# A change to a kernel

A Trainium2 kernel in raw Bass. Each change is traced through the code before it is run; then its result is given, and at the end why.

## The inputs

From the reference program:

~~~python
D_MODEL = 1024
BATCH = 1
SEQ = 256
DEPTH = 1
EPS = 1e-6
NEG_INF = -1e30
DN_HEADS = 4
DN_DK = 128
DN_DV = 128
DN_KEY_W = DN_HEADS * DN_DK
DN_VAL_W = DN_HEADS * DN_DV
DN_CONV = 4
DN_CHUNK = 64
N_DIR = 2
DA_GROUPS = ((128, 1), (512, 4), (2048, 16))
DA_HEADS = 4
DA_HD = 128
DA_W = len(DA_GROUPS) * DA_HEADS * DA_HD
RP_BUCKETS = 32
RP_MAX_DIST = 1024
PEER_HEADS = 8
PEER_NKEYS = 128
PEER_QDIM = 256
PEER_TOPK = 16
PEER_EXPERTS = PEER_NKEYS * PEER_NKEYS
PEER_TOKEN_BLOCK = 128
IN_WIDTHS = (DN_KEY_W, DN_KEY_W, DN_VAL_W, DN_VAL_W, N_DIR * DN_HEADS, N_DIR * DN_HEADS,
             DA_W, DA_W, DA_W, D_MODEL, D_MODEL)
DEPTH_2 = 2
N_MIXERS = 2
N_NSA_LAYERS = (DEPTH_2 + 1) // 2
N_HGRN_LAYERS = DEPTH_2 // 2
NSA_HEADS = 16
NSA_KV_GROUPS = 4
NSA_GROUP_SIZE = NSA_HEADS // NSA_KV_GROUPS
NSA_HEAD_DIM = D_MODEL // NSA_HEADS
NSA_Q_DIM = NSA_HEADS * NSA_HEAD_DIM
NSA_KV_DIM = NSA_KV_GROUPS * NSA_HEAD_DIM
CMP_BLOCK = 32
CMP_STRIDE = 16
SEL_BLOCK = 64
def setup_inputs(seed=0):
    out = dict(first_inputs(seed))
    for name, value in second_inputs(seed + 1).items():
        if name != "x":
            out[name + "_2"] = value
    return out
def setup_inputs(seed=0):
    import zlib
    import numpy as np
    out = dict(_drawn_inputs(seed))
    spreads = {}
    factors = {'dn_out_norm': 3.255,
     'ada_b_2': 3.428,
     'norm_g_2': 6.272,
     'nsa_q_gain_2': 8.0,
     'nsa_k_gain_2': 8.0,
     'nsa_cmp_pe_2': 8.0,
     'hgrn_lower_bounds_2': 8.0,
     'hgrn_out_gain_2': 8.0}
    for name, (base, spread) in spreads.items():
        noise = np.random.default_rng([zlib.crc32(name.encode()), seed]).standard_normal(out[name].shape)
        drawn = base * np.exp(spread * noise) if base else spread * noise
        out[name] = jnp.asarray(drawn.astype(out[name].dtype))
    for name, factor in factors.items():
        out[name] = (out[name] * factor).astype(out[name].dtype)
    return out
~~~

## The kernel

This version passes the check below. Parts that the changes do not touch are left out, as marked.

~~~python
from contextlib import ExitStack
import numpy as np
import concourse.bass as bass
from concourse import mybir
from concourse.alu_op_type import AluOpType as ALU
F32 = mybir.dt.float32
BF16 = mybir.dt.bfloat16
U32 = mybir.dt.uint32
F32R = mybir.dt.float32r
ACT = mybir.ActivationFunctionType
AX = mybir.AxisListType
P = 128
T = 256
NT = T // P
D = 1024
KD = D // P
# ... lines 17 to 19 left out
SLOTS = 3
SLOTW = KD * 512
C_ID, C_FLIP, C_ONES, C_UP, C_LO = (i * P for i in range(5))
# ... lines 23 to 25 left out
C_EPS = C_LL + LEVELS * P
C_IOTA = C_EPS + 1
# ... lines 28 to 50 left out
    cst = np.zeros((P, C_ALL), np.float32)
# ... lines 52 to 58 left out
        pair = (p[:, None] // (2 * b) == p[None, :] // (2 * b))
# ... lines 60 to 68 left out
    for g, (side, step) in enumerate(DILATIONS):
# ... lines 70 to 78 left out
    def link(ins):
        count[0] += 1
        ins.then_inc(sem, 1)
        eng.wait_ge(sem, count[0])
# ... lines 83 to 97 left out
        self.plan = []
        self.issued = 0
        self.taken = 0
# ... lines 101 to 106 left out
    def load(self, sp, upto):
        for n in range(self.issued, min(upto, len(self.plan))):
            if n >= SLOTS:
                sp.wait_ge(self.used, n - SLOTS + 1)
            src, k, width = self.plan[n]
            sp.dma_start(self.view(n, k, width), src).then_inc(self.loaded[n % SLOTS], 16)
            self.issued = n + 1
    def take(self, pe):
        n = self.taken
        self.taken = n + 1
        pe.wait_ge(self.loaded[n % SLOTS], 16 * (n // SLOTS + 1))
        _, k, width = self.plan[n]
        return self.view(n, k, width)
    def free(self, pe, made, n):
        pe.wait_ge(made, n)
        pe.sem_inc(self.used, 1)
class Stage:
    number = 0
    def __init__(self, S, name):
        Stage.number += 1
        self.S, self.nc, self.name, self.ctx, self.sems = S, S.nc, f"{name}{Stage.number}", ExitStack(), []
    def sb(self, name, shape, dt=F32):
        return self.ctx.enter_context(self.nc.sbuf_tensor(f"{self.name}_{name}", shape, dt))
    def sem(self, name):
        s = self.nc.alloc_semaphore(f"{self.name}_{name}")
        self.sems.append(s)
        return s
    def __enter__(self):
        return self
    def __exit__(self, kind, value, trace):
        if kind is None:
            if self.sems:
                self.nc.clear_and_free_semaphores(self.sems)
                self.nc.all_engine_barrier()
            self.ctx.close()
# ... lines 142 to 159 left out
        turned, made, copied, filled, stored = (st.sem(n) for n in (
            "turned", "vectors_made", "copied", "ones_row", "vectors_stored"))
# ... lines 162 to 213 left out
class Conditioning:
    def __init__(self, S, st, which, banks, column_bank):
        self.S, self.which, self.banks, self.cb = S, which, banks, column_bank
        self.row = st.sb("ada_row", [P, 2, P])
        self.made, self.moved, self.turned, self.taken = (st.sem(n) for n in (
            "ada_row_made", "ada_row_moved", "ada_row_turned", "ada_columns_taken"))
        self.stored = [st.sem(f"ada_gate_stored{i}") for i in range(2)]
    @staticmethod
    def plan(S, n):
        for c in range(6):
            S.w.add(S.dram["ada_w_2"][n // 2, n % 2][:, c * 512:(c + 1) * 512], 512)
    def tensor(self, pe, first=0, end=None):
        S, nc = self.S, self.S.nc
        first_of_group = S.cst[:, C_ID:C_ID + P].rearrange("p (g s) -> p g s", g=4)[:, :, 0]
        def turn(i, c):
# ... lines 229 to 249 left out
    def scalar(self, act, first=0, end=None):
        S = self.S
        total = 6 * len(self.which)
        for i in range(first, total if end is None else end):
            n, c = self.which[i // 6], i % 6
            act.wait_ge(self.made, i + 1)
            if i >= 2 and (i - 2) % 6 < 4:
                act.wait_ge(self.turned, (i - 2) // 6 * 4 + (i - 2) % 6 + 1)
            elif i >= 2:
                act.wait_ge(self.stored[i % 2], 16 * ((i - 2) // 6 + 1))
            act.activation(self.row[:, i % 2, :], S.ps[:, self.banks[i % 2], 0:P], ACT.Copy).then_inc(self.moved, 1)
            if c >= 4:
                act.wait_ge(self.moved, i + 1)
                act.dma_start(S.gate_rows[n, (c - 4) * 512:(c - 3) * 512].rearrange("(g n) -> g n", g=4),
                              self.row[0:97:32, i % 2, :]).then_inc(self.stored[i % 2], 16)
            if c == 4:
                act.wait_ge(self.turned, 4 * (i // 6 + 1))
                act.activation(S.ada_cols[:, n, :], S.ps[:, self.cb, 0:16], ACT.Copy).then_inc(self.taken, 1)
        if end in (None, total):
            for q in self.stored:
                act.wait_ge(q, 16 * len(self.which))
def condition(S, n):
    with Stage(S, "ada") as st:
        work = Conditioning(S, st, (n,), (0, 1), 2)
        with S.nc.Block() as block:
            @block.sync
            def _(sp):
                S.w.load(sp, S.w.taken + 6 + SLOTS)
            @block.scalar
            def _(act):
                work.scalar(act)
# ... lines 281 to 287 stand in the diff
        sq = st.sb("square", [P, D])
        ss = st.sb("sumsq", [P, NT])
        rs = st.sb("rstd", [P, NT])
        gr = st.sb("gain_row", [P, D])
        mod = st.sb("shift_scale", [P, 2 * KD])
        gate_in = st.sem("gate_in")
        shift = None
        if ada is not None:
# ... lines 296 to 301 stand in the diff
                if token_gain is not None:
                    sp.dma_start(gr[:, :], token_gain.partition_broadcast(P)).then_inc(row_in, 16)
# ... lines 304 to 310 stand in the diff
                    if a:
                        act.wait_ge(summed, a)
# ... lines 313 to 318 stand in the diff
                if ada is not None:
                    link(nc.vector.tensor_tensor(mod[:, :], S.ada_cols[:, ada, :], S.col[:, COL_ADA + ada * 24:COL_ADA + ada * 24 + 2 * KD], ALU.add))
                    link(nc.vector.tensor_scalar(gain, gain, 1.0, None, ALU.add))
                    link(nc.vector.tensor_tensor(gain, gain, S.col[:, COL_NG + ada * KD:COL_NG + (ada + 1) * KD], ALU.mult))
                dve.wait_ge(summed, NT)
                nc.vector.tensor_scalar(ss[:, :], ss[:, :], 1.0 / D, EPS, ALU.mult, ALU.add).then_inc(meaned, 1)
# ... lines 325 to 328 left out
                if token_gain is not None:
                    dve.wait_ge(row_in, 16)
                    dve.wait_ge(scaled, NT)
                    for a in range(NT):
                        nc.vector.tensor_tensor(keep[:, a, :], xn[:, a, :], gr[:, :], ALU.mult).then_inc(moved, 1)
                if turn:
                    for a in range(NT):
                        for half in range(2):
# ... lines 337 to 341 left out
                            if shift is None:
                                nc.vector.tensor_tensor(dst, src, g, ALU.mult).then_inc(moved, 1)
                            else:
                                s = shift[:, 4 * half:4 * half + 4].rearrange("p (k o) -> p k o", o=1).to_broadcast(wide)
                                link(nc.vector.tensor_tensor(dst, src, g, ALU.mult))
                                nc.vector.tensor_tensor(dst, dst, s, ALU.add).then_inc(moved, 1)
                if ada is not None:
                    dve.wait_ge(row_in, 16)
                    dve.wait_ge(gate_in, 16)
# ... lines 351 to 356 stand in the diff
                        for k in range(KD):
                            last = nc.tensor.transpose(S.ps[:, 2 * a + k // 4, (k % 4) * P:(k % 4 + 1) * P],
                                                       xn[:, a, k * P:(k + 1) * P], S.cst[:, C_ID:C_ID + P])
                            if k % 4 == 3:
                                last.then_inc(turned, 1)
def project(S, lhs, units, on_act=(), on_dve=(), pads=()):
# ... lines 363 to 366 left out
    with Stage(S, "project") as st:
# ... lines 368 to 371 left out
        made, act_moved, dve_moved, chain, padded = (st.sem(n) for n in ("made", "act_moved", "dve_moved", "chain", "padded"))
# ... lines 373 to 384 left out
        with nc.Block() as block:
# ... lines 386 to 389 left out
            def _(pe):
# ... lines 391 to 393 left out
                def free():
                    nonlocal used
                    if used and with_parts:
                        pe.wait_ge(made, used)
                        if b == 1:
                            pe.sem_inc(S.w.used, 1)
                        pe.sem_inc(spent, 1)
                    elif used:
                        S.w.free(pe, made, used)
                    used = 0
# ... lines 404 to 413 left out
                for u in units:
# ... lines 415 to 418 left out
                    fresh = w is None
# ... lines 420 to 461 left out
            def _(dve):
# ... lines 463 to 465 left out
                def split_block(b):
# ... lines 467 to 469 left out
                    dve.wait_ge(S.w.loaded[n % SLOTS], 16 * (n // SLOTS + 1))
                    if b >= 3:
                        dve.wait_ge(spent, b - 1)
                    for h in range(2):
                        part = half(h, k * width)
                        high_part(nc, high[:, part], w[:, part]).then_inc(masked, 1)
                        dve.wait_ge(masked, 2 * b + h - 1)
                        low_part(nc.vector, low[:, part], w[:, part], high[:, part]).then_inc(split_made, 1)
# ... lines 478 to 494 left out
def copy_units(dests):
    def mover(dst, act):
        def move(eng, bank, link):
            n = dst.free_size()
            src = bank[:, 0:n]
            if len(dst.shape) == 3:
                src = src.rearrange("p (a b) -> p a b", a=dst.shape[1])
            return eng.activation(dst, src, ACT.Copy) if act else eng.tensor_copy(dst, src)
        return move
    on_act = {i: mover(d, True) for i, d in enumerate(dests) if i % 2 == 0}
    on_dve = {i: mover(d, False) for i, d in enumerate(dests) if i % 2 == 1}
    return on_act, on_dve
NH = 4
HD = 128
def plan_mix(S):
    w_in = S.dram["w_in"][0]
    for c in range(4):
# ... lines 512 to 517 stand in the diff
    S.w.add(S.dram["w_branch_da"][0], 1024)
    for c in range(4):
        S.w.add(w_in[:, 6672 + c * 512:6672 + (c + 1) * 512], 512)
    for c in range(2):
        S.w.add(S.dram["w_out"][0][:, c * 512:(c + 1) * 512], 512)
def deltanet_inputs(S, x, z, ab, q, k, v):
    nc = S.nc
    with Stage(S, "conv") as st:
        y = st.sb("convolved", [P, 12, T])
        sq = st.sb("squares", [P, 8, T])
        chain, convolved, activated, squared, summed, rooted, inverted = (st.sem(n) for n in (
            "chain", "convolved", "activated", "squared", "summed", "rooted", "inverted"))
        norm = S.ps[:, 0:4, :].rearrange("p b (h t) -> p (b h) t", h=2)
        work = Conditioning(S, st, (0,), (4, 5), 6)
        with nc.Block() as block:
# ... lines 533 to 536 left out
            def _(dve):
# ... lines 538 to 554 left out
                for half, dst in ((0, q), (1, k)):
                    dve.wait_ge(rooted, half + 1)
                    part = sq[:, 4 * half:4 * half + 4, :]
# ... lines 558 to 587 left out
def deltanet(S, ab, q, k, v, o):
# ... lines 589 to 592 left out
    with Stage(S, "delta") as st:
# ... lines 594 to 610 left out
        lt = st.sb("lmat", [P, 4, NH, P])
        tm = st.sb("inverse", [P, 4, NH, P])
# ... lines 613 to 618 stand in the diff
                 "sig", "state_rows", "pool_chain", "sigb", "gexp", "g_rows")
        s = {n: st.sem(n) for n in names}
# ... lines 621 to 628 left out
        with nc.Block() as block:
            @block.sync
# ... lines 631 to 637 stand in the diff
                act.wait_ge(s["chain"], 1)
                link(act.activation(scr[:, 0, :], tmp[:, :, :].rearrange("p a c -> p (a c)"), ACT.Abs))
                link(act.activation(scr[:, 0, :], scr[:, 0, :], ACT.Exp, scale=-1.0))
                link(act.activation(scr[:, 1, :], scr[:, 0, :], ACT.Ln, bias=S.cst[:, C_ONES:C_ONES + 1]))
                act.wait_ge(s["in_ab"], 32)
# ... lines 643 to 653 stand in the diff
                    act.wait_ge(s["rows_read"], n + 1)
                    act.activation(dec[:, n, :, :], dec[:, n, :, :], ACT.Exp).then_inc(s["gexp"], 1)
                for n in range(4 * LEVELS):
# ... lines 657 to 659 left out
                    act.activation(pr[:, n % 2, :, :], bank(n % 2), ACT.Copy).then_inc(s["prod_read"], 1)
            @block.vector
            def _(dve):
# ... lines 663 to 687 left out
                nc.vector.tensor_tensor(dg[:, :, :, :], last_g[:, :, :, :], gc[:, :, :, :], ALU.subtract).then_inc(s["g_rows"], 1)
# ... lines 689 to 691 left out
                for n in range(4):
                    dve.wait_ge(s["turned"], n + 1)
                    dst = (kt if n < 2 else vt)[:, n % 2, :, :]
                    nc.vector.tensor_copy(dst, bank(4 + n % 2)).then_inc(s["turned_read"], 1)
# ... lines 696 to 712 left out
                for level in range(LEVELS):
                    for n, (r, a) in enumerate(GROUPS):
# ... lines 715 to 717 left out
                        nc.vector.tensor_tensor(tm[:, n, :, :], tm[:, n, :, :], bank(b), ALU.subtract).then_inc(s["upd_read"], 1)
                        nc.vector.tensor_tensor(tt[:, n, :, :], tt[:, n, :, :], bank(b + 1), ALU.subtract).then_inc(s["upd_read"], 1)
# ... lines 720 to 739 left out
                for r, n in enumerate(SECOND):
                    dve.wait_ge(s["s_made"], r + 3)
                    nc.vector.tensor_tensor(dec[:, n, :, :], dec[:, n, :, :], bank(6 + r), ALU.subtract).then_inc(s["s_read"], 1)
                for a in range(NT):
                    dve.wait_ge(s["o_made"], a + 1)
                    nc.vector.tensor_copy(o[:, a, :, :], bank(a)).then_inc(s["turned_read"], 1)
# ... lines 746 to 754 left out
                        nc.gpsimd.tensor_tensor(mk[:, i % 2, :, :], lt[:, n, :, :], wide(S.cst[:, c:c + P]), ALU.mult).then_inc(s["masked"], 1)
            @block.tensor
# ... lines 757 to 762 stand in the diff
                    mm(S.ps[:, 6, r * 8:r * 8 + 8], tri, g[:, r, :, :].rearrange("p a h -> p (a h)")).then_inc(s["gcum_made"], 1)
                for n, (r, a) in enumerate(GROUPS):
# ... lines 765 to 770 stand in the diff
                    a = n % 2
                    for h in range(NH):
                        src = (k if n < 2 else v)[:, h, a * P:(a + 1) * P]
                        last = nc.tensor.transpose(bank(4 + n % 2)[:, h, :], src, S.cst[:, C_ID:C_ID + P])
# ... lines 775 to 800 left out
                def second(i):
# ... lines 802 to 850 left out
def head_norm_gate_turn(S, o, z, gain, nh, dst):
    nc = S.nc
    with Stage(S, "headnorm") as st:
# ... lines 854 to 856 left out
        gain_in, squared, summed, rooted, ready, turned, moved, chain = (st.sem(n) for n in (
# ... lines 858 to 905 left out
        scored, maxed, exped, turned, copied, valued, normed, chain, flipped, moved = (st.sem(n) for n in (
            "scored", "maxed", "exped", "turned", "copied", "valued", "normed", "chain", "flipped", "moved"))
# ... lines 908 to 924 left out
                def score(i):
                    a, h = unit[i]
                    if a == 0:
                        pe.wait_ge(hank_in[h], 3 * 16)
                    if i >= 2:
                        pe.wait_ge(exped, i - 1)
                    for g in range(3):
                        out = scores(i)[:, g * T:(g + 1) * T]
                        nc.tensor.matmul(out, aq[:, g * NH + h, a * P:(a + 1) * P], ak[:, g * NH + h, :], start=True, stop=False)
                        last = nc.tensor.matmul(out, S.cst[:, C_FLIP:C_FLIP + P],
                                                hank[:, g * NH + h, P - a * P:P - a * P + T], start=False, stop=True)
                    last.then_inc(scored, 1)
# ... lines 937 to 996 left out
def transpose_model(S, src, dst):
    nc = S.nc
    with Stage(S, "turn") as st:
        turned, moved = st.sem("turned"), st.sem("moved")
# ... lines 1001 to 1016 left out
def run_mix(S):
    nc, W = S.nc, S.w
    with ExitStack() as ctx:
        def sb(name, shape):
            return ctx.enter_context(nc.sbuf_tensor(name, shape, F32))
        norm_stage(S, S.col[:, COL_MIX:COL_MIX + KD])
        odT = sb("o_dn_t", [P, NH, T])
        with ExitStack() as inner:
            def sbi(name, shape):
                return inner.enter_context(nc.sbuf_tensor(name, shape, F32))
# ... lines 1027 to 1029 left out
            with nc.sbuf_tensor("conv_in", [P, 12, T + 3], F32) as x:
# ... lines 1031 to 1042 left out
            with nc.sbuf_tensor("o_dn", [P, NT, NH, HD], F32) as o:
# ... lines 1044 to 1046 left out
        with ExitStack() as inner:
            def sbi(name, shape):
                return inner.enter_context(nc.sbuf_tensor(name, shape, F32))
# ... lines 1050 to 1074 left out
        gates = sb("gates", [P, NT, 2 * D])
# ... lines 1076 to 1078 left out
        units, on_act = [], {}
# ... lines 1080 to 1097 left out
def out_projection(S, gate=None):
    units, on_dve = [], {}
    with ExitStack() as ctx:
        tmp = ctx.enter_context(S.nc.sbuf_tensor(f"gated{S.w.taken}", [P, 4, 512], F32)) if gate is not None else None
        for c in range(2):
            units += [("token", 0), ("token", 1), "next"]
            for a in range(NT):
                def add(eng, bank, link, a=a, c=c):
                    part = S.h[:, a, c * 512:(c + 1) * 512]
# ... lines 1107 to 1112 left out
PH = 8
TOPK = 16
NKEYS = 128
PICKS = PH * TOPK
LOT = 8
# ... lines 1118 to 1195 stand in the diff
                    for c in range(2):
                        last = nc.tensor.matmul(S.ps[:, 2 * a + c, :], diag[:, t % 4, :], v_rows(t)[:, c * BANK:(c + 1) * BANK],
                                                start=(i == 0), stop=(i == PICKS - 1))
# ... lines 1199 to 1219 stand in the diff
            def _(dve):
                link = linker(dve, chain)
                done = [0]
                def settle(n):
                    done[0] += n
                    dve.wait_ge(batch, done[0])
                def top16(rows, values, index, n):
                    for r in range(n):
                        nc.vector.max(values[:, r, 0:8], rows[:, r, :]).then_inc(batch, 1)
                    settle(n)
                    yield
                    for r in range(n):
                        nc.vector.max_index(index[:, r, 0:8], values[:, r, 0:8], rows[:, r, :]).then_inc(batch, 1)
                    settle(n)
                    yield
                    for r in range(n):
                        nc.vector.match_replace(rows[:, r, :], values[:, r, 0:8], rows[:, r, :], -3e38).then_inc(batch, 1)
                    settle(n)
                    yield
                    for r in range(n):
                        nc.vector.max(values[:, r, 8:16], rows[:, r, :]).then_inc(batch, 1)
                    settle(n)
                    yield
                    for r in range(n):
# ... lines 1244 to 1310 stand in the diff
                    nc.vector.tensor_tensor(S.h[:, a, :], S.h[:, a, :], S.ps[:, 2 * a:2 * a + 2, :].rearrange("p c n -> p (c n)"),
# ... lines 1312 to 1329 stand in the diff
O_KC, O_VC, O_KS, O_VS, O_KW, O_VW, O_GL = (D + i * KG * DH for i in range(7))
def plan_nsa(S):
    w = S.dram["nsa_w_in_2"][0]
# ... lines 1333 to 1337 left out
def nsa_prepare(S, x, qT, kT, kcT, VC, hank, hank_in):
    nc = S.nc
    NHQ = QH + 2 * KG
    with Stage(S, "nsa_prep") as st:
# ... lines 1342 to 1355 left out
        gain_in, rows_in, w_in, zeroed, gained, squared, summed, rooted, ready, turned, moved, chain, hidden, pe_read, acted, kc_made, kc_sq, kc_sum, kc_root, kc_ready, kc_turned, vc_made = (
            st.sem(n) for n in ("gains_in", "pe_rows_in", "compress_w_in", "zeroed", "gained", "squared", "summed", "rooted", "ready", "turned", "moved",
# ... lines 1358 to 1370 left out
        with nc.Block() as block:
# ... lines 1372 to 1407 left out
            def _(dve):
                link = linker(dve, chain)
                def move(i):
                    a, t = jobs[i]
                    dve.wait_ge(turned, i + 1)
                    dst, ix, c = turns[t]
                    d = dst[0:DH, ix[0]:ix[0] + 4, a * P:(a + 1) * P] if dst is qT else dst[0:DH, ix[0], :, a * P:(a + 1) * P]
                    nc.vector.tensor_copy(d, S.ps[0:DH, i % 6, :].rearrange("p (h t) -> p h t", h=4)).then_inc(moved, 1)
# ... lines 1416 to 1425 left out
                for (lo, c, n), gain in zip(parts, (0, 2, 3)):
                    for a in range(NT):
                        part = heads(c, n)[:, a]
# ... lines 1429 to 1495 left out
        gates = st.sb("gates", [P, NT, QH, 3])
# ... lines 1497 to 1511 left out
        units = [(a, h) for a in range(NT) for h in range(QH)]
        N = len(units)
        keys = lambda a: (a + 1) * P
# ... lines 1515 to 1620 left out
                def score(i):
                    a, h = units[i]
                    if i >= 3:
                        pe.wait_ge(exped, 2 * (i - 2))
                    for b in range(2):
                        out = S.ps[:, score_bank[i % 3], b * T:b * T + keys(a)]
                        nc.tensor.matmul(out, qT[:, h, a * P:(a + 1) * P], kT[:, b, h // QR, 0:keys(a)], start=True, stop=False)
                        last = nc.tensor.matmul(out, flip, hank[:, h, P - a * P:P - a * P + keys(a)], start=False, stop=True)
                    last.then_inc(scored, 1)
# ... lines 1630 to 1662 left out
    norm_stage(S, None, ada=0)
    with ExitStack() as ctx:
        def sb(name, shape):
            return ctx.enter_context(nc.sbuf_tensor(name, shape, F32))
        x = sb("nsa_x", [P, NT, O_GL + 3 * QH])
        qT = sb("nsa_q_t", [P, QH, T])
# ... lines 1669 to 1671 left out
        units, dests = [], []
# ... lines 1673 to 1683 left out
NG, NE, FF = 4, 16, 512
# ... lines 1685 to 1708 left out
    norm_stage(S, None, ada=2 * layer + 1)
# ... lines 1710 to 1724 left out
        both = st.sb("token_hot", [P, NT, NE])
# ... lines 1726 to 1752 left out
        place = places[:, 0:P].rearrange("p (o n) -> p o n", o=1)
        token = places[:, P:P + 2 * NT].rearrange("p (q o) -> p q o", o=1)
        router_in, scored, chain, shifted, exped, hot_made, counted, placed, indexed, experts_known = (st.sem(n) for n in (
            "router_in", "scored", "chain", "shifted", "exped", "hot_made", "counted", "placed", "indexed", "experts_known"))
# ... lines 1757 to 1773 left out
        iota = lambda n: S.cst[:, C_IOTA:C_IOTA + n].rearrange("p (o n) -> p o n", o=1).to_broadcast([P, NT, n])
# ... lines 1775 to 1781 left out
                def load(m, src):
                    _, k, width = S.w.plan[n0 + m]
                    sp.wait_ge(split_made, 2 * (m - SLOTS) + 2)
                    sp.dma_start(S.w.view(n0 + m, k, width), src).then_inc(S.w.loaded[(n0 + m) % SLOTS], 16)
# ... lines 1786 to 2070 left out
        S.w.taken = n0 + N
HH = 8
# ... lines 2073 to 2083 left out
        subbed, sigmoided, made, logged, turned, moved, summed, chain, lbed = (st.sem(n) for n in (
            "subtracted", "sigmoids", "decay_made", "logged", "turned", "moved", "summed", "chain", "bounds"))
        work = Conditioning(S, st, (3,), (4, 5), 6)
# ... lines 2087 to 2142 left out
        subbed, absed, exped, q_scaled, k_scaled, made, kept = (st.sem(n) for n in (
            "subtracted", "absolute", "decays", "q_scaled", "k_scaled", "made", "kept"))
# ... lines 2145 to 2213 left out
        subbed, exped, scaled, turned, moved, stated, state_moved, made, out_moved, chain = (st.sem(n) for n in (
            "subtracted", "exped", "scaled", "turned", "moved", "stated", "state_moved", "made", "out_moved", "chain"))
# ... lines 2216 to 2262 left out
def run_hgrn(S):
    nc = S.nc
    norm_stage(S, None, ada=2)
    with ExitStack() as ctx:
        def sb(name, shape=(P, HH, T)):
            return ctx.enter_context(nc.sbuf_tensor(f"hgrn_{name}", list(shape), F32))
        qT, f = sb("q_t"), sb("f_t")
        v, g = sb("v", (P, NT, D)), sb("g", (P, NT, D))
        units, on_act, on_dve = [], {}, {}
# ... lines 2272 to 2286 left out
        kT, cum, at = sb("k_t"), sb("cum"), sb("scores_t")
# ... lines 2288 to 2291 left out
        with nc.sbuf_tensor("hgrn_o", [P, NT, HH, P], F32) as o, nc.sbuf_tensor("hgrn_w", [P, 3, D], F32) as w:
# ... lines 2293 to 2298 left out
def program(nc, dram, out, segments=SEGMENTS):
    S = Shared()
    S.nc, S.dram = nc, dram
    with ExitStack() as ctx:
        S.h = ctx.enter_context(nc.sbuf_tensor("h", [P, NT, D], F32))
        S.hT = ctx.enter_context(nc.sbuf_tensor("h_t", [P, KD, T], F32))
        S.cst = ctx.enter_context(nc.sbuf_tensor("constants", [P, C_W], F32))
        S.col = ctx.enter_context(nc.sbuf_tensor("columns", [P, COL_W], F32))
        S.cond = ctx.enter_context(nc.sbuf_tensor("cond", [P, KD], F32))
        S.ada_cols = ctx.enter_context(nc.sbuf_tensor("ada_columns", [P, 4, 2 * KD], F32))
        S.gate_rows = nc.dram_tensor("gate_rows", (4, D), F32, kind="Internal").ap()
        S.ps = ctx.enter_context(nc.psum_tensor("psum", [P, 8, BANK], F32))
        S.vec = nc.dram_tensor("bias_of_relative_position", (28, BANK), F32, kind="Internal").ap()
        S.moe_x = [nc.dram_tensor(f"moe_tokens{i}", (T, D), F32, kind="Internal").ap() for i in range(2)]
        S.moe_y = [nc.dram_tensor(f"moe_results{i}", (NB * P, D), F32, kind="Internal").ap() for i in range(2)]
        S.w = WeightStream(nc, ctx)
        S.ring_view = lambda slot, k, width: S.w.view(slot, k, width)
        S.out_stored = ctx.enter_context(nc.semaphore("out_stored"))
        for plan, _ in segments:
            plan(S)
        setup(S)
        for n, (_, run) in enumerate(segments):
            with nc.sbuf_tensor(f"ada_gate{n}", [P, D if run not in (run_mix, run_peer) else 1], F32) as S.gate:
# ... lines 2322 to 2327 left out
def kernel(**inputs):
    import concourse.bacc as bacc
    from concourse.bass_utils import run_bass_kernel_spmd
    nc = bacc.Bacc("TRN2", target_bir_lowering=False, num_devices=1)
# ... lines 2332 to 2337 stand in the diff
    out = nc.dram_tensor("out", (1, T, D), F32, kind="ExternalOutput").ap()
    program(nc, dram, out)
    return run_bass_kernel_spmd(nc, [arrays], core_ids=[0]).results[0]["out"]
~~~

## The check

Each version is built for the chip and then run in the instruction-level simulator with its race detector on. The run must end, and the outputs must be finite and agree with the reference within bounds. A version can fail by a data race, a semaphore race, a deadlock, NaN or inf, wrong values, a read of memory that it has not written, or a refusal by the build. The simulator fills memory that was never written with NaN and refuses most reads of bytes that still belong to an earlier tile.

## Change 1, to the kernel above

~~~diff
--- before.py
+++ after.py
@@ -281,7 +281,7 @@
             @block.tensor
             def _(pe):
                 work.tensor(pe)
-def norm_stage(S, gain, ada=None, token_gain=None, keep=None, turn=True):
+def norm_stage(S, gain, ada=None, token_gain=None, keep=None, turn=True, extra=None):
     nc = S.nc
     with Stage(S, "norm") as st:
         xn = st.sb("normalised", [P, NT, D])
@@ -296,6 +296,7 @@
             shift, gain = mod[:, 0:KD], mod[:, KD:2 * KD]
         summed, meaned, rooted, scaled, turned, moved, row_in, chain = (st.sem(n) for n in (
             "summed", "meaned", "rooted", "scaled", "turned", "moved", "row_in", "chain"))
+        work = Conditioning(S, st, (extra,), (4, 5), 6) if extra is not None else None
         with nc.Block() as block:
             @block.sync
             def _(sp):
@@ -304,7 +305,7 @@
                 if ada is not None:
                     sp.dma_start(gr[:, :], S.dram["ada_b_2"][ada // 2, ada % 2:ada % 2 + 1, 2 * D:3 * D].partition_broadcast(P)).then_inc(row_in, 16)
                     sp.dma_start(S.gate[:, :], S.gate_rows[ada:ada + 1, :].partition_broadcast(P)).then_inc(gate_in, 16)
-                S.w.load(sp, S.w.taken + SLOTS)
+                S.w.load(sp, S.w.taken + (6 if work else 0) + SLOTS)
             @block.scalar
             def _(act):
                 for a in range(NT):
@@ -313,6 +314,8 @@
                     act.activation(sq[:, :], S.h[:, a, :], ACT.Square, accum_out=ss[:, a:a + 1]).then_inc(summed, 1)
                 act.wait_ge(meaned, 1)
                 act.activation(rs[:, :], ss[:, :], ACT.Sqrt).then_inc(rooted, 1)
+                if work:
+                    work.scalar(act)
             @block.vector
             def _(dve):
                 link = linker(dve, chain)
@@ -351,6 +354,8 @@
                     nc.vector.tensor_tensor(S.gate[:, :], S.gate[:, :], gr[:, :], ALU.add).then_inc(moved, 1)
             @block.tensor
             def _(pe):
+                if work:
+                    work.tensor(pe)
                 if turn:
                     for a in range(NT):
                         pe.wait_ge(scaled, a + 1)
@@ -512,6 +517,7 @@
         S.w.add(w_in[:, c * 512:(c + 1) * 512], 512)
     S.w.add(w_in[:, 2048:2064], 16)
     Conditioning.plan(S, 0)
+    Conditioning.plan(S, 1)
     for c in range(9):
         S.w.add(w_in[:, 2064 + c * 512:2064 + (c + 1) * 512], 512)
     S.w.add(S.dram["w_branch_dn"][0], 1024)
@@ -613,6 +619,7 @@
         tt = st.sb("inverse_t", [P, 4, NH, P])
         mk = st.sb("masked", [P, 2, NH, P])
         pr = st.sb("product", [P, 2, NH, P])
+        work = Conditioning(S, st, (1,), (4, 5), 7)
         names = ("in_ab", "chain", "act_chain", "g_ready", "gcum_made", "gcum_copied", "rows_made", "rows_read",
                  "grams_made", "grams_read", "turned", "turned_read", "masked", "prod_made", "prod_read", "upd_made",
                  "upd_read", "rhs_ready", "u_made", "u_read", "s_made", "s_read", "w_made", "w_read", "o_made", "softplus",
@@ -631,7 +638,7 @@
             def _(sp):
                 sp.dma_start(pdt[:, :], S.dram["dn_dt_bias"].rearrange("l r h -> l (r h)").partition_broadcast(P)).then_inc(s["in_ab"], 16)
                 sp.dma_start(pal[:, :], S.dram["dn_a_log"].rearrange("l r h -> l (r h)").partition_broadcast(P)).then_inc(s["in_ab"], 16)
-                S.w.load(sp, S.w.taken + SLOTS)
+                S.w.load(sp, S.w.taken + 6 + SLOTS)
             @block.scalar
             def _(act):
                 link = linker(act, s["act_chain"])
@@ -643,11 +650,13 @@
                 link(act.activation(pal[:, :], pal[:, :], ACT.Exp))
                 for a in range(NT):
                     act.activation(scr[:, 2, 8 * a:8 * a + 8], ab[:, a, 8:16], ACT.Exp, scale=-1.0).then_inc(s["sigb"], 1)
+                work.scalar(act, 0, 3)
                 act.wait_ge(s["gcum_copied"], 2)
                 link(act.activation(egc[:, :, :, :], gc[:, :, :, :], ACT.Exp))
                 for i, n in enumerate(SECOND):
                     act.wait_ge(s["rows_made"], n + 1)
                     act.activation(eg[:, i, :, :], bank(n), ACT.Exp).then_inc(s["state_rows"], 1)
+                work.scalar(act, 3)
                 act.wait_ge(s["g_rows"], 1)
                 link(act.activation(dg[:, :, :, :], dg[:, :, :, :], ACT.Exp))
                 for n in range(4):
@@ -757,6 +766,7 @@
             def _(pe):
                 def mm(out, lhsT, rhs, start=True, stop=True):
                     return nc.tensor.matmul(out, lhsT, rhs, start=start, stop=stop)
+                work.tensor(pe, 0, 3)
                 pe.wait_ge(s["g_ready"], 1)
                 for r in range(2):
                     tri = up if r == 0 else lo
@@ -765,6 +775,7 @@
                     for h in range(NH):
                         last = mm(bank(n)[:, h, :], g[:, r, a, h:h + 1].to_broadcast([P, P]), up if r == 0 else lo)
                     last.then_inc(s["rows_made"], 1)
+                work.tensor(pe, 3, 6)
                 for n in range(4):
                     if n >= 2:
                         pe.wait_ge(s["turned_read"], n - 1)
@@ -1118,78 +1129,88 @@
 def plan_peer(S):
     for c in range(4):
         S.w.add(S.dram["peer_wq"][0][:, c * 512:(c + 1) * 512], 512)
-    for n in range(1, 3):
-        Conditioning.plan(S, n)
-def peer_experts(S, qT, x2):
+    Conditioning.plan(S, 2)
+def peer_layer(S, x2):
     nc = S.nc
-    RA, HA = 2 * PH, PH
+    PARTS, HEADS = 4, PH // 4
+    RA = 2 * HEADS
+    LOT = HEADS * TOPK
     N = NT * PICKS
-    OWN, BUFS = 6, 9
-    PER = 3
-    EXP = PER * 15 + 4
-    with Stage(S, "experts") as st:
-        keys = st.sb("sub_keys", [P, 4 * PH, P])
-        sk, skT = keys[:, 0:2 * PH, :], keys[:, 2 * PH:4 * PH, :]
-        cand = keys[:, 0:2 * PH, :].rearrange("p (r b) n -> p r (b n)", b=2)
-        sc = st.sb("scores", [P, NT * RA, P])
-        sv = st.sb("top_values", [P, NT, RA, TOPK])
+    BUFS = 9
+    PHASES, SHIFT = 21, 12
+    chunks = [(a, c) for a in range(NT) for c in range(PARTS)]
+    with Stage(S, "peer") as st:
+        skT = st.sb("sub_keys_t", [P, 2 * PH, P])
+        qT = st.sb("q_t", [P, 2 * PH, T])
+        sc = st.sb("scores", [P, NT * 2 * PH, P])
+        sv = st.sb("top_values", [P, RA, TOPK])
         si = st.sb("top_index", [P, RA, TOPK], U32)
         sif = st.sb("top_index_f", [P, RA, TOPK])
-        cv = st.sb("cand_values", [P, NT, HA, TOPK])
-        ci = st.sb("cand_index", [P, HA, TOPK], U32)
-        part = st.sb("index_part", [P, 2, PICKS], U32)
-        partf = st.sb("index_part_f", [P, 2, PICKS])
-        pick = st.sb("picked", [P, 2, PICKS])
-        gs = st.sb("gate_sum", [P, HA])
+        cand = st.sb("candidates", [P, HEADS, TOPK * TOPK])
+        cv = st.sb("cand_values", [P, 2 * HEADS, TOPK])
+        ci = st.sb("cand_index", [P, HEADS, TOPK], U32)
+        part = st.sb("index_part", [P, 2, LOT], U32)
+        partf = st.sb("index_part_f", [P, 2, LOT])
+        pick = st.sb("picked", [P, 2, LOT])
+        gs = st.sb("gate_sum", [P, HEADS])
         experts = st.sb("index", [P, N], U32)
         gates = st.sb("gates", [P, N])
-        fresh = st.sb("uv_rows", [P, OWN, 2 * D])
+        rows_of = st.sb("uv_rows", [P, BUFS - 1, 2 * D])
+        old_x = S.hT[:, :, :].rearrange("p k t -> p (k t)")
         dots = st.sb("dots", [P, N])
         act_of = st.sb("gelu", [P, N])
         diag = st.sb("weight_diagonal", [P, 4, P])
-        old_q, old_x = qT.rearrange("p (b r) t -> p b (r t)", b=2), S.hT[:, :, :].rearrange("p k t -> p (k t)")
-        work = Conditioning(S, st, (1, 2), (4, 5), 6)
-        keys_in, turned, turned_read, scored, stored, chain, batch, shifted, exped, chosen = (st.sem(n) for n in (
-            "keys_in", "turned", "turned_read", "scored", "stored", "chain", "batch", "shifted", "exped", "chosen"))
+        keys_in, q_made, q_moved, scored, stored, chain, batch, shifted, exped, chosen = (st.sem(n) for n in (
+            "keys_in", "q_made", "q_moved", "scored", "stored", "chain", "batch", "shifted", "exped", "chosen"))
         rows_in = [st.sem(f"rows_in{j}") for j in range(BUFS)]
         dotted, geared, diag_made, summed, taken = (st.sem(n) for n in ("dotted", "gelu_made", "diagonal_made", "pick_summed", "sum_taken"))
         def buffer(t):
-            b = t % BUFS
-            return fresh[:, b, :] if b < OWN else old_q[:, b - OWN, :] if b < OWN + 2 else old_x
+            return rows_of[:, t % BUFS, :] if t % BUFS < BUFS - 1 else old_x
         u_rows = lambda t: buffer(t)[:, 0:D]
         v_rows = lambda t: buffer(t)[:, D:2 * D]
         with nc.Block() as block:
             @block.sync
             def _(sp):
-                sp.dma_start(sk[:, :, :], S.dram["peer_sub_keys"].rearrange("l h c k q -> k (l h c) q")).then_inc(keys_in, 16)
-                S.w.load(sp, S.w.taken + 12 + SLOTS)
+                sp.dma_start(skT[:, :, :], S.dram["peer_keys_t"]).then_inc(keys_in, 16)
+                S.w.load(sp, S.w.taken + PARTS + SLOTS)
             @block.gpsimd
             def _(pool):
                 for t in range(N):
-                    if t % PICKS == 0:
-                        pool.wait_ge(chosen, t // PICKS + 1)
+                    if t % LOT == 0:
+                        pool.wait_ge(chosen, t // LOT + 1)
                     if t >= BUFS:
                         pool.wait_ge(summed, t - BUFS + 1)
-                    elif t == OWN:
-                        pool.wait_ge(scored, 8)
+                    elif t == BUFS - 1:
+                        pool.wait_ge(q_made, 2 * PARTS)
                     nc.gpsimd.indirect_dma_start(buffer(t), None, S.dram["peer_uv"],
                                                  bass.IndirectOffsetOnAxis(ap=experts[:, t:t + 1], axis=0)).then_inc(rows_in[t % BUFS], 16)
             @block.tensor
             def _(pe):
-                pe.wait_ge(keys_in, 16)
-                for b in range(4):
-                    for j in range(4):
-                        last = nc.tensor.transpose(S.ps[:, b, j * P:(j + 1) * P], sk[:, 4 * b + j, :], S.cst[:, C_ID:C_ID + P])
-                    last.then_inc(turned, 1)
-                pe.wait_ge(turned_read, 4)
-                for b in range(8):
-                    for j in range(4):
-                        a, hc = divmod(4 * b + j, 2 * PH)
-                        last = nc.tensor.matmul(S.ps[:, b, j * P:(j + 1) * P], qT[:, hc, a * P:(a + 1) * P], skT[:, hc, :],
-                                                start=True, stop=True)
-                    last.then_inc(scored, 1)
-                pe.wait_ge(stored, 8)
-                work.tensor(pe)
+                def queries(c):
+                    w = S.w.take(pe)
+                    for b in range(2):
+                        if c:
+                            pe.wait_ge(q_moved, 2 * (c - 1) + b + 1)
+                        for j in range(2):
+                            for k in range(KD):
+                                last = nc.tensor.matmul(S.ps[:, 4 + b, j * T:(j + 1) * T], w[:, k, (2 * b + j) * P:(2 * b + j + 1) * P], S.hT[:, k, :],
+                                                        start=(k == 0), stop=(k == KD - 1))
+                        last.then_inc(q_made, 1)
+                def score(c):
+                    if c == 0:
+                        pe.wait_ge(keys_in, 16)
+                    pe.wait_ge(q_moved, 2 * c + 2)
+                    for a in range(NT):
+                        if c:
+                            pe.wait_ge(stored, 2 * (c - 1) + a + 1)
+                        for j in range(RA):
+                            last = nc.tensor.matmul(S.ps[:, 6 + a, j * P:(j + 1) * P], qT[:, RA * c + j, a * P:(a + 1) * P], skT[:, RA * c + j, :],
+                                                    start=True, stop=True)
+                        last.then_inc(scored, 1)
+                for c in range(PARTS):
+                    queries(c)
+                    score(c)
+                    S.w.free(pe, q_made, 2 * c + 2)
                 for t in range(N):
                     a, i = divmod(t, PICKS)
                     pe.wait_ge(diag_made, t + 1)
@@ -1199,21 +1220,28 @@
                     last.then_inc(summed, 1)
             @block.scalar
             def _(act):
-                def exponent(a):
-                    act.wait_ge(shifted, a + 1)
-                    act.activation(cv[:, a], cv[:, a], ACT.Exp).then_inc(exped, 1)
-                for b in range(4):
-                    act.wait_ge(turned, b + 1)
-                    act.activation(skT[:, 4 * b:4 * b + 4, :].rearrange("p r n -> p (r n)"), S.ps[:, b, :], ACT.Copy).then_inc(turned_read, 1)
-                for b in range(8):
-                    act.wait_ge(scored, b + 1)
-                    act.activation(sc[:, 4 * b:4 * b + 4, :].rearrange("p r n -> p (r n)"), S.ps[:, b, :], ACT.Copy).then_inc(stored, 1)
-                work.scalar(act, 0, 7)
+                def move(c):
+                    for b in range(2):
+                        act.wait_ge(q_made, 2 * c + b + 1)
+                        act.activation(qT[:, RA * c + 2 * b:RA * c + 2 * b + 2, :].rearrange("p r t -> p (r t)"), S.ps[:, 4 + b, :],
+                                       ACT.Copy).then_inc(q_moved, 1)
+                    for a in range(NT):
+                        act.wait_ge(scored, 2 * c + a + 1)
+                        act.activation(sc[:, a * 2 * PH + RA * c:a * 2 * PH + RA * (c + 1), :].rearrange("p r n -> p (r n)"), S.ps[:, 6 + a, :],
+                                       ACT.Copy).then_inc(stored, 1)
+                def exponent(m):
+                    act.wait_ge(shifted, m + 1)
+                    values = cv[:, HEADS * (m % 2):HEADS * (m % 2 + 1), :]
+                    act.activation(values, values, ACT.Exp).then_inc(exped, 1)
+                move(0)
                 exponent(0)
-                work.scalar(act, 7)
+                for c in range(1, PARTS):
+                    move(c)
+                exponent(1)
                 for t in range(N):
-                    if t == EXP:
-                        exponent(1)
+                    m, at = divmod(t, PHASES)
+                    if at == SHIFT + 1 and m + 2 < len(chunks):
+                        exponent(m + 2)
                     act.wait_ge(dotted, t + 1)
                     act.activation(act_of[:, t:t + 1], dots[:, t:t + 1], ACT.Gelu_apprx_tanh).then_inc(geared, 1)
             @block.vector
@@ -1244,67 +1272,69 @@
                         nc.vector.max_index(index[:, r, 8:16], values[:, r, 8:16], rows[:, r, :]).then_inc(batch, 1)
                     settle(n)
                     yield
-                def choose(a):
-                    dve.wait_ge(stored, 4 * a + 4)
-                    rows_of = sc[:, a * RA:(a + 1) * RA, :]
-                    yield from top16(rows_of, sv[:, a], si, RA)
-                    dve.wait_ge(turned, 4)
+                def choose(m):
+                    a, c = chunks[m]
+                    dve.wait_ge(stored, 2 * c + a + 1)
+                    scores = sc[:, a * 2 * PH + RA * c:a * 2 * PH + RA * (c + 1), :]
+                    best = cv[:, HEADS * (m % 2):HEADS * (m % 2 + 1), :]
+                    yield from top16(scores, sv, si, RA)
                     link(nc.vector.tensor_copy(sif[:, :, :], si[:, :, :]))
-                    pair = lambda x, c: x.rearrange("p (r c) k -> p c r k", c=2)[:, c]
-                    cube = [P, HA, TOPK, TOPK]
+                    pair = lambda x, c: x[:, :, :].rearrange("p (r c) k -> p c r k", c=2)[:, c]
+                    cube = [P, HEADS, TOPK, TOPK]
                     rows_i = lambda x: x.rearrange("p r (k o) -> p r k o", o=1).to_broadcast(cube)
                     rows_j = lambda x: x.rearrange("p r (o k) -> p r o k", o=1).to_broadcast(cube)
-                    link(nc.vector.tensor_tensor(cand.rearrange("p r (i j) -> p r i j", i=TOPK), rows_i(pair(sv[:, a], 0)),
-                                                 rows_j(pair(sv[:, a], 1)), ALU.add))
+                    link(nc.vector.tensor_tensor(cand[:, :, :].rearrange("p r (i j) -> p r i j", i=TOPK), rows_i(pair(sv, 0)),
+                                                 rows_j(pair(sv, 1)), ALU.add))
                     yield
-                    yield from top16(cand, cv[:, a], ci, HA)
-                    shift = pick[:, 0, :].rearrange("p (r k) -> p r k", r=HA)
-                    link(nc.vector.tensor_tensor(shift, cv[:, a], cv[:, a, :, 0:1].to_broadcast([P, HA, TOPK]), ALU.subtract))
-                    nc.vector.tensor_copy(cv[:, a], shift).then_inc(shifted, 1)
+                    yield from top16(cand, best, ci, HEADS)
+                    shift = pick[:, 0, :].rearrange("p (r k) -> p r k", r=HEADS)
+                    link(nc.vector.tensor_tensor(shift, best, best[:, :, 0:1].to_broadcast([P, HEADS, TOPK]), ALU.subtract))
+                    nc.vector.tensor_copy(best, shift).then_inc(shifted, 1)
                     cif = ci[:, :, :].rearrange("p r k -> p (r k)")
                     link(nc.vector.tensor_scalar(part[:, 0, :], cif, 4, None, ALU.logical_shift_right))
                     link(nc.vector.tensor_scalar(part[:, 1, :], cif, TOPK - 1, None, ALU.bitwise_and))
+                    yield
                     link(nc.vector.tensor_copy(partf[:, :, :], part[:, :, :]))
                     yield
-                    spots = rows_of.rearrange("p r n -> p (r n)")
+                    spots = scores.rearrange("p r n -> p (r n)")
                     e2 = spots.rearrange("p (n j) -> p n j", j=TOPK)
-                    e4 = spots.rearrange("p (r k j) -> p r k j", r=HA, k=TOPK)
+                    e4 = spots.rearrange("p (r k j) -> p r k j", r=HEADS, k=TOPK)
                     for c in range(2):
-                        place = partf[:, c, :].rearrange("p (n o) -> p n o", o=1).to_broadcast([P, PICKS, TOPK])
-                        iota = S.cst[:, C_IOTA:C_IOTA + TOPK].rearrange("p (o j) -> p o j", o=1).to_broadcast([P, PICKS, TOPK])
+                        place = partf[:, c, :].rearrange("p (n o) -> p n o", o=1).to_broadcast([P, LOT, TOPK])
+                        iota = S.cst[:, C_IOTA:C_IOTA + TOPK].rearrange("p (o j) -> p o j", o=1).to_broadcast([P, LOT, TOPK])
                         link(nc.vector.tensor_tensor(e2, place, iota, ALU.is_equal))
                         yield
                         link(nc.vector.tensor_tensor(e4, e4, rows_j(pair(sif, c)), ALU.mult))
                         yield
                         link(nc.vector.tensor_reduce(pick[:, c, :], e2, AX.X, ALU.add))
                         yield
-                    mine = slice(a * PICKS, (a + 1) * PICKS)
+                    mine = slice(m * LOT, (m + 1) * LOT)
                     link(nc.vector.scalar_tensor_tensor(pick[:, 0, :], pick[:, 0, :], float(NKEYS), pick[:, 1, :], ALU.mult, ALU.add))
                     link(nc.vector.tensor_copy(experts[:, mine], pick[:, 0, :]))
                     dve.sem_inc(chosen, 1)
-                    dve.wait_ge(exped, a + 1)
-                    link(nc.vector.tensor_reduce(gs[:, :], cv[:, a], AX.X, ALU.add))
+                    yield
+                    dve.wait_ge(exped, m + 1)
+                    link(nc.vector.tensor_reduce(gs[:, :], best, AX.X, ALU.add))
                     link(nc.vector.reciprocal(gs[:, :], gs[:, :]))
-                    link(nc.vector.tensor_tensor(gates[:, mine].rearrange("p (r k) -> p r k", r=HA), cv[:, a],
-                                                 gs[:, :].rearrange("p (r o) -> p r o", o=1).to_broadcast([P, HA, TOPK]), ALU.mult))
-                    yield
+                    link(nc.vector.tensor_tensor(gates[:, mine].rearrange("p (r k) -> p r k", r=HEADS), best,
+                                                 gs[:, :].rearrange("p (r o) -> p r o", o=1).to_broadcast([P, HEADS, TOPK]), ALU.mult))
                 def weigh(t):
                     dve.wait_ge(geared, t + 1)
                     if t >= 4:
                         dve.wait_ge(summed, t - 3)
                     nc.vector.tensor_scalar(diag[:, t % 4, :], S.cst[:, C_ID:C_ID + P], act_of[:, t:t + 1], gates[:, t:t + 1],
                                             ALU.mult, ALU.mult).then_inc(diag_made, 1)
-                for _ in choose(0):
-                    pass
-                second = choose(1)
+                for m in range(2):
+                    for _ in choose(m):
+                        pass
+                later = (step for m in range(2, len(chunks)) for step in choose(m))
                 for t in range(N):
                     dve.wait_ge(rows_in[t % BUFS], 16 * (t // BUFS + 1))
                     nc.vector.scalar_tensor_tensor(u_rows(t), u_rows(t), 1.0, x2[:, t // PICKS, :], ALU.mult, ALU.mult,
                                                    accum_out=dots[:, t:t + 1]).then_inc(dotted, 1)
                     if t:
                         weigh(t - 1)
-                    if t % PER == PER - 1:
-                        next(second, None)
+                    next(later, None)
                 weigh(N - 1)
                 for a in range(NT):
                     dve.wait_ge(summed, (a + 1) * PICKS)
@@ -1312,18 +1342,10 @@
                                             ALU.add).then_inc(taken, 1)
 def run_peer(S):
     nc = S.nc
-    with ExitStack() as ctx:
-        def sb(name, shape, dt=F32):
-            return ctx.enter_context(nc.sbuf_tensor(name, shape, dt))
-        x2 = sb("peer_x", [P, NT, D])
+    with nc.sbuf_tensor("peer_x", [P, NT, D], F32) as x2:
         norm_stage(S, S.col[:, COL_FFN:COL_FFN + KD], token_gain=S.dram["norm_ffn"], keep=x2)
-        with nc.sbuf_tensor("peer_q_t", [P, 2 * PH, T], F32) as qT:
-            units = []
-            for c in range(4):
-                units += [("feature", 0), ("feature", 2), "next"]
-            project(S, S.hT, units, *copy_units([qT[:, 2 * i:2 * i + 2, :] for i in range(8)]))
-            peer_experts(S, qT[:, :, :], x2)
-        norm_stage(S, None, token_gain=S.dram["norm_final"].rearrange("(l d) -> l d", l=1), keep=S.h, turn=False)
+        peer_layer(S, x2)
+    norm_stage(S, None, token_gain=S.dram["norm_final"].rearrange("(l d) -> l d", l=1), keep=S.h, turn=False, extra=2)
 QH, KG, QR, DH = 16, 4, 4, 64
 CB, CS, NC = 32, 16, 15
 CPAD = 32
@@ -2332,6 +2354,7 @@
     cst, onehot = shape_constants()
     arrays = {name: np.ascontiguousarray(a) for name, a in inputs.items()}
     arrays["cst"], arrays["onehot"] = cst, onehot
+    arrays["peer_keys_t"] = np.ascontiguousarray(arrays.pop("peer_sub_keys")[0].transpose(3, 0, 1, 2).reshape(P, 2 * PH, NKEYS))
     arrays["peer_uv"] = np.concatenate([arrays.pop("peer_u")[0], arrays.pop("peer_v")[0]], axis=1)
     dram = {name: nc.dram_tensor(name, a.shape, mybir.dt.from_np(a.dtype), kind="ExternalInput").ap()
             for name, a in arrays.items()}
~~~

### Trace

1. Hunks in order.
- `norm_stage` gains `extra`: a `Conditioning` on banks 4, 5 and 6, six more weight loads, and calls on ScalarE and TensorE.
- `plan_mix` adds `Conditioning.plan(S, 1)`.
- `deltanet` gains `work` for n=1 on banks (4,5) with column bank 7, split 0..2 and 3..5 on ScalarE and TensorE.
- `plan_peer` keeps four query blocks and plan 2.
- `peer_experts` becomes `peer_layer`: queries in banks 4-5, scores in 6-7, expert sums in 0-3, eight chunks of 32 picks, nine row buffers (the last is `S.hT`).
- `run_peer` moves the final norm out of `peer_x` and passes `extra=2`.
- `kernel` builds `peer_keys_t` on the host.

2. Is the weight stream still taken in plan order? The mix plan begins with five blocks, six for n=0 (taken in conv), six for n=1 (taken in delta), then nine more. Peer has four, then six for n=2 in the final norm. Each sync block is traced before its tensor block, so `S.w.taken + 6 + SLOTS` uses the old count. The takes match the plan.

3. `norm_stage` with `extra=2`, `turn=False`. PE runs only `work.tensor`, and no instruction of that stage outside `work` touches PSUM. ScalarE reaches `work.scalar` after `rooted`, so DVE is not held up. `scalar` ends on `act.wait_ge(q, 16 * len(self.which))`: chunk 4 raises `stored[0]` to 16 and chunk 5 raises `stored[1]` to 16. Both waits are met. `ada_cols[:, 2]` and `gate_rows[2]` are written in this stage, before `run_hgrn` reads them.

4. Delta: can the split deadlock? ScalarE's first part needs `made` 1, 2, 3 and, at i=2, `turned` 1. PE does tiles 0..2 first. Tile 0's turn needs `moved` 1, for which ScalarE needs only `chain` 1 from DVE. PE then waits `g_ready`; the softplus on ScalarE precedes the added call. The second part follows `rows_made`, which PE produces before `work.tensor(pe, 3, 6)`. i=3 needs `turned` 2, i=4 needs 3, i=5 needs 4. The body of `tensor` is left out, but a turn lagging by one or two tiles meets all of these.

5. Delta banks. Rows fill banks 0-3, gcum 6, conditioning 4, 5 and 7. After `work.tensor(pe, 3, 6)`, PE transposes into `bank(4 + n % 2)`, waiting on `turned_read` only from n=2. Tile 4 sits in bank 4 and tile 5 in bank 5, and ScalarE reads both with `act.activation(self.row...)` after `made` 5 and 6. Is transpose n=0 or n=1 ordered after those reads? `S.w.free(pe, made, n)` would order only the matmuls. A wait on `moved` 6 would have to stand in `tensor`, and those lines are left out. No printed line in the delta block supplies it. The PSUM page of the Trainium skill says a TensorE write and a ScalarE read of one bank and quadrant collide, with no arbitration. This place stays open.

6. Column bank 7 is read by ScalarE at chunk 4, after `turned` 4. Its later writers are the state products, read through `bank(6 + r)`; their waits are left out. ScalarE's `gexp` follows `work.scalar(act, 3)`, so products that use the exponentials come after that read.

7. Host keys: axes (h, c, k, q) become (q, h, c, k), reshaped to [128, 16, 128]. `skT[:, hc, :]` is therefore the transposed key block, query dimension on partitions. That agrees with the removed PE transpose.

8. Queries. Feature 4c+2b+j goes to bank 4+b, columns j*256, and is copied to `qT[:, 4c+2b:4c+2b+2]`. Each j group closes before the next opens, so the bit clear of the second `start` does no harm. For c=1, b=0 PE waits `q_moved` 1; for c=3, b=1 it waits 6. Each is the copy of that bank's previous use.

9. Scores. c=0 waits the keys and `q_moved` 2. c=3, a=1 waits `stored` 6, the count of c=2, a=1 (2*2+1+1). `score` writes banks 6 and 7 only, the experts 0-3. No bank is shared.

10. Start-up order. ScalarE does `move(0)`, then `exponent(0)`, which waits `shifted` 1. DVE's `choose(0)` needs `stored` 1 and raises it. PE meanwhile can sit at `q_moved` 4. `choose(1)` needs `stored` 3 from `move(1)`, then `exped` 2 after `move(3)`, which needs nothing further from DVE. There is no cycle.

11. Interleave: does `PHASES = 21` match the generator? Yields are 5, 1, 5, 1, 1, 6, 1, which is 20. The 21st `next` runs the gate tail and also the next chunk's first step, so the period is 20, not 21. Chunk 2+k raises `shifted` at t=20k+11 and waits `exped` at t=20k+20. ScalarE runs that exponent before t=21k+13, needing `dotted` 21k+13; DVE at its wait has already issued 20k+21. That holds for k up to 8, and k stops at 5 (118 against 121). The mismatch is harmless.

12. `chosen` for chunk 2+k comes at t=20k+19, while its rows are first needed at 64+32k. Pool runs at most nine ahead. For k=5, 119 precedes 224. Gates arrive one step later, also early enough.

13. Reuse. `cv` alternates by m%2, and chunk m+2 writes its half after DVE has waited `exped` m+1 and linked the gates. `scores` holds 4*128 = 512 values, equal to LOT*TOPK. `c` is rebound only after `scores` is formed.

14. `old_x` overlays `S.hT`. At t=8 Pool waits `q_made` 8, the last query matmul, and matmuls complete in order. Later reuses wait `summed, t - BUFS + 1`, which follows DVE's product and PE's read. No reader of `hT` is left unprotected.

15. Space. Peer replaces about 111.5 KiB (with the old `qT`) by about 114 KiB, and delta grows by 1 KiB. The totals cannot be formed from printed lines.

16. Weighing. The peer rewrite closes at each wait. The only open risk is the delta transposes entering banks 4 and 5 after the conditioning rows; if the left-out `tensor` has no tail wait on `moved`, a race comes first. The riskiest new access that does close is the row gather into `S.hT`, closed by `pool.wait_ge(q_made, 2 * PARTS)`. The forecast is a pass, with that bank hand-over as the main doubt.

Verdict before the run: it passes the check (chance of passing: 60 in 100).

### Result

The version failed with a data race.

~~~text
PsumBankConflict: PSUM bank conflict (core 0): PE WRITE(psum) and the earlier Activation READ(psum) both use PSUM bank 4, partitions 0-31, and nothing orders them: the earlier instruction is Activation instruction #53 and engine PE is only synchronized with Activation instructions through #52.
Prior Instruction I-1120 : ACT Activation wait:S[delta5_ada_row_turned]>=3 out=[dt.float32@delta5_ada_row_set:[[256, 128], [1, 128]]] in=[dt.float32@psum_set+2048:[[4096, 128], [1, 128]], 0, 1, 0] func=ActivationFunctionType.Copy  update:S[delta5_ada_row_moved]++1
Current Instruction I-1796 :  PE Matmult out=[dt.float32@psum_set+2048:[[4096, 128], [1, 128]]] in=[dt.float32@constants_set:[[2449, 128], [1, 128]], dt.float32@dn_k_set:[[1024, 128], [1, 128]]] start_tensor_calc=True stop_tensor_calc=True is_transpose=True tile_size=(128, 128) tile_position=(0, 0) 
~~~

## Trying a fix

Step 5 found it: the ScalarE copy waiting for `turned` 3 is tile 4's read of bank 4, #53, and the PE transpose is n=0 into `bank(4)`, synchronized only through #52. Tile 5 and bank 5 share the gap, so PE needs `moved` 6.

~~~diff
--- before.py
+++ after.py
@@ -777,4 +777,5 @@
                     last.then_inc(s["rows_made"], 1)
                 work.tensor(pe, 3, 6)
+                pe.wait_ge(work.moved, 6)
                 for n in range(4):
                     if n >= 2:
~~~

Count 6 comes after both last row copies and, in ScalarE order, after the column read of bank 7, so all three banks are handed over. ScalarE reaches it with `made` 6 and `turned` 4, likely issued by the preceding call, so no cycle appears. No space is added. The rewritten peer stage has not been shown to run yet and is the main remaining risk. Chance of passing: 77 in 100.

The patched version passed the check.

The pass confirms that waiting for `moved` 6 supplies the missing order and that no second fault stood behind it in the check; the patched version was not run on a chip. The patch cures the fault. It orders a little more than transpose n=0 needs, which is `moved` 5: n=0 now also waits for tile 5's copy. The forecast's `turned` 4 rests on left-out lines of `tensor`, as its "likely" says.

## Why change 1 failed

The rule is in the Trainium skill's PSUM page: a TensorE write and a ScalarE read of one bank and quadrant must not overlap, and nothing arbitrates. Before the change `deltanet` had no conditioning rows in banks 4 and 5, and in the old peer stage PE wrote only banks 0 to 3 after them. On a chip an overlap raises `PSUM_COLLISION`, and a late read can take transposed keys as the gate row.

The trace in hindsight. Step 5 reached the exact place and noted that no printed line in the delta block supplies the order. Step 16 then forecast a pass, with an unproved tail wait on `moved` inside `tensor` as its main doubt.

The printed `scalar` argued against that wait. It waits `turned` only where `(i - 2) % 6 < 4` and otherwise `stored`, so four tiles per group are turned and tiles 4 and 5 go out by `act.dma_start`. Turning tile 3, or reusing its bank for tile 5, needs `moved` no higher than 4. Nothing in the conditioning work that PE does likely calls for 5 or 6, so a new PE writer of those banks directly after the call needed its own wait.

The recounts in steps 8, 9, 11 and 12 hold: the yields sum to 20, and 118 stays below 121. Step 6 left the later writers of bank 7 open. In the patched version the wait for `moved` 6 also puts them after the column read, which ScalarE issues before tile 5's copy.

To carry over. When a helper that uses PSUM banks is moved in front of other TensorE work on the same banks, check that each new TensorE write is ordered after the last read of its bank by another engine, including reads of tiles that the helper's own TensorE code never waits for.
